# A change to a kernel

A Trainium2 kernel in raw Bass. Each change is traced through the code before it is run; then its result is given, and at the end why.

## The inputs

From the reference program:

~~~python
D_MODEL = 1024
BATCH = 1
SEQ = 512
DEPTH = 2
CTX_LEN = 256
GRID_W = 64
EPS = 1e-6
A_WIDTH = D_MODEL // 4
A_HEADS = 4
A_HEAD_DIM = A_WIDTH // A_HEADS
CHUNK = 128
B_WIDTH = D_MODEL // 2
B_HEADS = 4
B_V_DIM = B_WIDTH // B_HEADS
B_QK_DIM = B_V_DIM // 2
ROPE_AXIS_DIM = B_QK_DIM // 2
ROPE_THETA = 10000.0
Q_BLOCK = 128
C_WIDTH = D_MODEL // 4
C_CONV = 31
MIX_WIDTH = A_WIDTH + B_WIDTH + C_WIDTH
QK_COLS = B_HEADS * 2 * B_QK_DIM
COL_A = 0
COL_Q = COL_A + 2 * A_WIDTH
COL_K = COL_Q + QK_COLS
COL_V = COL_K + QK_COLS
COL_C = COL_V + B_WIDTH
IN_COLS = COL_C + 2 * C_WIDTH
D_FF = ((8 * D_MODEL // 3 + 127) // 128) * 128
FFN_CONV = 3
F32 = jnp.float32
HEAD_DIM = 64
A_HEADS_2 = 8
A_KV_HEADS = 2
A_GROUP = A_HEADS_2 // A_KV_HEADS
B_HEADS_2 = 8
NA_ROWS = 8
NA_COLS = 16
MLA_HEADS = 16
MLA_Q_LORA = 768
MLA_KV_LORA = 256
MLA_NOPE_DIM = 64
MLA_ROPE_DIM = 32
MLA_V_DIM = 64
D_FF_2 = 2816
CONV_WIDTH = 3
N_MOD = 6
DEEPNORM_ALPHA = (2 * DEPTH) ** 0.25
def setup_inputs(seed=0):
    out = dict(first_inputs(seed))
    for name, value in second_inputs(seed + 1).items():
        if name != "x":
            out[name + "_2"] = value
    return out
def setup_inputs(seed=0):
    import zlib
    import numpy as np
    out = dict(_drawn_inputs(seed))
    spreads = {}
    factors = {'ln_v_g': 3.447,
     'ln_v_b': 7.989,
     'b_s': 7.976,
     'q_norm_g': 6.572,
     'k_norm_g': 6.123,
     'subln_g': 2.703,
     'conv_b': 8.0,
     'ln_c_g': 4.355,
     'ln_c_b': 8.0,
     'ffn_conv_b': 5.193,
     'ctx_2': 8.0,
     'c_ctx_2': 4.069,
     'l0_q_gain_2': 8.0,
     'l0_k_gain_2': 8.0,
     'l0_rpb_2': 6.536,
     'l0_ln1_b_2': 2.817,
     'l0_conv_b_2': 8.0,
     'l0_ln2_b_2': 2.819,
     'l1_cq_gain_2': 8.0,
     'l1_ckv_gain_2': 8.0,
     'l1_w_uq_2': 5.805,
     'l1_ln1_b_2': 2.945,
     'l1_conv_b_2': 36.073,
     'l1_ln2_b_2': 2.876}
    for name, (base, spread) in spreads.items():
        noise = np.random.default_rng([zlib.crc32(name.encode()), seed]).standard_normal(out[name].shape)
        drawn = base * np.exp(spread * noise) if base else spread * noise
        out[name] = __import__('jax').numpy.asarray(drawn.astype(out[name].dtype))
    for name, factor in factors.items():
        out[name] = (out[name] * factor).astype(out[name].dtype)
    return out
~~~

## The kernel

This version passes the check below. Parts that the changes do not touch are left out, as marked.

~~~python
import math
from contextlib import ExitStack, contextmanager
import numpy as np
import concourse.bass as bass
from concourse import mybir
ALU = mybir.AluOpType
ACT = mybir.ActivationFunctionType
AX = mybir.AxisListType
F32 = mybir.dt.float32
F32R = mybir.dt.float32r
P = 128
D = 1024
DC = D // P
LAT, CTX = 512, 256
TOK = LAT + CTX
NTC = TOK // P
GRID_W = 64
EPS = 1e-6
FFC = 22
HFF = FFC // 2
# ... lines 21 to 43 left out
    row, col = (pos // GRID_W).astype(np.float32), (pos % GRID_W).astype(np.float32)
# ... lines 45 to 64 left out
        self.t0 = None
# ... lines 66 to 68 left out
def build(nc, d, out):
# ... lines 70 to 72 left out
        x.t0 = sum(y.n for y in lin)
        lin.append(x)
        return x
    layers = []
    for blk in range(2):
# ... lines 78 to 126 left out
    with ctx:
# ... lines 128 to 138 left out
        X = place("X", [P, DC, TOK])
        hh0 = at[0]
        HH = place("HH", [P, DC, TOK], F32R)
        HL = place("HL", [P, DC, TOK], F32R)
        big0 = at[0]
        BIG = place("BIG", [P, 22 * TOK])
        big = lambda c: BIG[:, c * TOK:(c + 1) * TOK]
# ... lines 146 to 158 left out
        TMP = [place(f"TMP{i}", [P, TOK]) for i in range(3)]
        CST = place("CST", [P, CONST_COLS])
        PCOL = place("PCOL", [P, 2, P])
        MODS = [place(f"MOD{i}", [P, 2, 48]) for i in range(2)]
        MUL = place("MUL", [P, 2, 2, DC])
# ... lines 164 to 166 left out
        LAM = SM[:, 0:8]
# ... lines 168 to 203 left out
        HLF = place("HLF", [P, DC, TOK], F32, hh0 + DC * TOK * 4)
# ... lines 205 to 219 left out
        PS = [bank(f"PS{i}") for i in range(4)]
        LIN = PS[0:2]
        STAT, AUX = PS[2], PS[3]
        biasd = nc.dram_tensor("bias_rows", (64, 120 * 32), F32, kind="Internal").ap()
        def sem(name):
            return ctx.enter_context(nc.semaphore(name))
        class S:
# ... lines 227 to 229 left out
            tile_free = sem("tile_free")
# ... lines 231 to 238 left out
            act_step = sem("act_step")
            dve_step = sem("dve_step")
# ... lines 241 to 264 left out
            mean_in = sem("mean_in")
            mean_done = sem("mean_done")
            centered = sem("centered")
# ... lines 268 to 270 left out
            alpha_done = sem("alpha_done")
            gains_ready = sem("gains_ready")
# ... lines 273 to 280 stand in the diff
            qk_ready = sem("qk_ready")
            mix_in = sem("mix_in")
            mix_hi = sem("mix_hi")
            mix_ready = sem("mix_ready")
# ... lines 285 to 315 left out
            squares = sem("squares")
# ... lines 317 to 350 left out
            def seen(self, sem, n=1, lag=0):
                self.taken[sem] = self.taken.get(sem, 0) + n
                return max(self.taken[sem] - lag, 0)
            def one(self, sem, at=None):
                if at is None:
                    self.made[sem] = self.made.get(sem, 0) + 1
                    at = self.made[sem]
                self.last = (sem, at)
                return 1
        PARAMS = {}
        for li, L in enumerate(layers):
# ... lines 362 to 388 left out
        def par(li, n, c=0, parts=slice(0, P)):
# ... lines 390 to 402 left out
        for half in range(2):
# ... lines 404 to 434 left out
        def norm_chunks(name):
            return {"G": (2, 3), "C": (16, 17)}.get(name) or (qk_chunk(name),)
        def norm_toks(name, T):
            return TOK if name[0] == "K" else T
        def par_bank(n):
# ... lines 440 to 445 stand in the diff
        MOD_ACC = AUX[:, 0:256]
        def mod_columns(n0, n1):
            return AUX[:, 256 + n0:256 + n1]
        lead_next = {x.t0 + x.n: y.lead for x, y in zip(lin, lin[1:])}
        def tiles(x, body):
            for j in range(x.n):
                body(j, x.t0 + j, j % 2)
        def up_place(up, j, s):
            return AUX if up.lead and j == 2 else LIN[s % 2]
# ... lines 455 to 478 left out
        def attention_groups(L):
            blk, l = L["blk"], L["l"]
# ... lines 481 to 510 left out
        before = dict(steps=0, rounds=0, act=0, dve=0, halves=0, pool=0, weighed=0)
# ... lines 512 to 628 left out
        for L in layers:
# ... lines 630 to 715 left out
                sp.wait_ge(S.tile_done, L["w_out"].t0 + 1)
# ... lines 717 to 730 left out
        def _(pool):
# ... lines 732 to 776 left out
            def fill_bias():
# ... lines 778 to 784 left out
                for row in range(64):
                    u, c = row // 16, query_cols(row // 16)[row % 16]
                    start = min(max(c - 8, 0), 48)
                    split = 16 - start % 16
                    block = start // 16 - u if u < 3 else start // 48
                    for b, a, n, k in ((block, 16 - split, split, 0), (block + 1, 0, 16 - split, split)):
# ... lines 791 to 799 stand in the diff
                    pool.wait_ge(S.rope_free, w.seen(S.rope_free))
                    load_rows(2 * li + 1)
# ... lines 802 to 807 left out
                    if blk == 1 and l == 0:
                        up = layers[li - 1]["ffn"][1][0]
                        pool.wait_ge(S.tile_done, up.t0 + up.n)
                        stage_tokens(d["ctx_2"][0], CTX // P, LAT // P)
# ... lines 812 to 817 stand in the diff
                    for n, dst in enumerate((COS0, SIN0)):
                        pool.dma_start(dst[:], d["ropes"][blk, n]).then_inc(S.rope_landed, 16)
# ... lines 820 to 824 left out
                elif l == 0:
                    for n, dst in enumerate((COS, SIN)):
# ... lines 827 to 841 stand in the diff
            return e, AUX[:, 896:896 + k], SM[:, 16 + 12 * (n % 2):16 + 12 * (n % 2) + k]
        def many(grp):
            return len(grp) >= 6
        @block.tensor
        def _(pe):
# ... lines 847 to 857 left out
            def tile(t, kc, toks, hi, lo, out=None, mid=None, chunk=None, spare=False):
                slot = t % 2
                pe.wait_ge(S.hi_ready, t + 1)
                if t >= 2 and not spare:
                    pe.wait_ge(S.tile_free, t if out is not None else t - 1)
# ... lines 863 to 903 left out
            def linear(x, hi, lo, also=None, ready=None, order=range(DC), mid=None, chunk=None, spare=False, between=None):
                def body(j, t, s):
                    if j < x.lead:
                        if j == 0:
                            lead(x, hi, lo, ready, order, between)
                    else:
                        tile(t, x.kc, x.toks[j], hi, lo, None, mid and (lambda: mid(j)), None if j else chunk, spare and j == 2)
                    if also:
                        also(j)
                tiles(x, body)
# ... lines 914 to 997 left out
            def rs_read():
                if w.taken.get(S.rs_free, 0):
                    pe.wait_ge(S.rs_free, w.taken[S.rs_free])
                if w.taken.get(S.inverse_ready, 0):
                    pe.wait_ge(S.inverse_ready, w.taken[S.inverse_ready])
            def norm_parts(toks, center, chunk, full=True, summed=False):
                def statistics(n, grp):
# ... lines 1005 to 1014 left out
                    if many(grp):
                        pe.wait_ge(S.sq_added, w.seen(S.sq_added, 1 if summed else len(grp) - 1))
                        squares = [TMP[2]]
                    else:
                        first = w.taken.get(S.sq_ready, 0)
                        pe.wait_ge(S.sq_ready, w.seen(S.sq_ready, len(grp)))
                        squares = [TMP[(first + k) % 2] for k in range(len(grp))]
# ... lines 1022 to 1038 left out
            def norm(groups, toks, center, chunk, full=True, summed=False):
                rs_read()
                statistics, broadcast = norm_parts(toks, center, chunk, full, summed)
                n0 = w.made.get(S.rs_done, 0)
# ... lines 1043 to 1047 left out
            def token_sums(T, o, part, first, last_part):
                for a, m in spans(T):
                    last = mm(o[:, a:a + m], ONES[:, 0:1].to_broadcast([P, P]), part[:, a:a + m], first, last_part)
                return last
            def rms_sums(T):
                rs_read()
# ... lines 1054 to 1072 stand in the diff
                for b in batches:
                    if before := w.seen(S.turn_free, 1, 2):
                        pe.wait_ge(S.turn_free, before)
                    ps = (STAT, AUX)[turns[0] % 2]
# ... lines 1077 to 1080 left out
            def turns_read():
                if positive(w.taken.get(S.turn_free, 0)):
                    pe.wait_ge(S.turn_free, w.taken.get(S.turn_free, 0))
# ... lines 1084 to 1217 left out
            for li, L in enumerate(layers):
                blk, l, T = L["blk"], L["l"], L["T"]
# ... lines 1220 to 1258 left out
                if blk == 0:
                    def also(j):
                        if j == 2:
                            pe.wait_ge(S.lam_exp, li + 1)
                        if li == 0:
                            first_modulation(j)
                        for job in END.get(j, ()):
                            mixer_job(li, L, job)
# ... lines 1267 to 1287 left out
                if blk == 0:
# ... lines 1289 to 1297 left out
                    def head_norm(n):
# ... lines 1299 to 1302 left out
                elif l == 0:
                    pe.wait_ge(S.tile_free, L["w_in"].t0 + 18)
# ... lines 1305 to 1307 left out
                else:
# ... lines 1309 to 1317 left out
                    linear(L["w_in"], HH, HL, None, S.h_ready, mid=latent_jobs)
                    q0, k0, v0 = L["heads"][0]
                    pe.wait_ge(S.cq_ready, w.seen(S.cq_ready, 2))
                    linear(k0, CKH, CKL)
                    query_sums(n0 + 1, range(6))
                    linear(v0, CKH, CKL)
                    query_spread(n0 + 1)
                    w.seen(S.mix_hi, 4 * 2 + 2)
                    linear(L["q_rope"], CQH, CQL, None, S.cq_ready, range(6))
# ... lines 1327 to 1341 stand in the diff
                            if j in (3, 5):
                                turn_rows(2 * li + 3 + (j - 3) // 2)
                            if j == 6 and li == 0:
                                lam_sums(lam_bank(1))
                    linear(dn, MH, ML, next_layer, chunk=pair_ready)
                if li < 3:
# ... lines 1348 to 1354 stand in the diff
                for j in range(LAT // P):
                    last = pe.transpose(OUT_BANKS[j][:, c * P:(c + 1) * P], X[:, c, j * P:(j + 1) * P], IDENT)
# ... lines 1357 to 1359 left out
        def _(act):
# ... lines 1361 to 1363 left out
            EPSB = LAM[:, 7:8]
# ... lines 1365 to 1367 left out
            def split(t, s, kc):
# ... lines 1369 to 1372 left out
                act.activation(SPH[slot][:, 0:kc, :], RAW[slot][:, 0:kc, :], ACT.Copy).then_inc(S.hi_ready, 1)
# ... lines 1374 to 1380 left out
            def linear(x, evac, early=None, ahead=False):
                def body(j, t, s):
                    if x.lead and j < 2:
                        split_next(t + 1)
                    elif t + 1 < n_tiles and not (x.lead and j == 2):
                        split_next(t)
                    if early:
                        early(j)
                    if ahead:
                        split_next(t + 1)
                    evac(j, t, x.t0 + s)
                    if j == x.n - 1 and lead_next.get(t + 1) and not ahead:
                        split_next(t + 1)
                tiles(x, body)
            def squares_with(x, T, also=None):
                def evac(j, t, s):
                    if also:
                        also(j, t, s)
                    act.wait_ge(S.tile_free, t + 1)
                    act.wait_ge(*w.last)
                    act.activation(TMP[(s - x.t0) % 2][:, 0:T], X[:, j, 0:T], ACT.Square)\
                        .then_inc(S.sq_part, w.one(S.sq_part))
# ... lines 1403 to 1417 left out
            def norm(groups, toks, chunk, dim, center=False, full=True, summed=False, ahead=None):
                def root():
                    column_root(toks, dim, full)
                for grp in groups:
# ... lines 1422 to 1426 left out
                    if many(grp):
                        for k, c in enumerate(grp):
                            if center:
                                act.wait_ge(S.centered, w.seen(S.centered))
                            if k > 2:
                                act.wait_ge(S.sq_added, w.taken.get(S.sq_added, 0) + k - 2)
                            act.wait_ge(*w.last)
                            act.activation(TMP[k % 2 if k else 2][:, 0:toks], chunk(c)[:, 0:toks], ACT.Square)\
# ... lines 1435 to 1441 left out
                    for c in grp:
                        if center:
                            act.wait_ge(S.centered, w.seen(S.centered))
# ... lines 1445 to 1465 stand in the diff
                    if c >= 2:
                        act.wait_ge(S.h_ready, lows + c - 1)
                    for n, (a, m) in enumerate(spans(T)):
                        act.wait_ge(*w.last)
                        act.activation(TMP[c % 2][:, a:a + m], X[:, c, a:a + m], ACT.Identity, scale=MUL[:, k, n, c:c + 1],
                                       bias=MODS[li % 2][:, n, 24 * k + c:24 * k + c + 1]).then_inc(S.act_step, w.one(S.act_step))
                    act.wait_ge(*w.last)
                    act.activation(HH[:, c, 0:T], TMP[c % 2][:, 0:T], ACT.Copy).then_inc(S.h_hi, w.one(S.h_hi))
            def residual_scale(c, T):
                act.wait_ge(*w.last)
                act.activation(X[:, c, 0:T], X[:, c, 0:T], ACT.Identity, scale=N2[:, c:c + 1], bias=N2[:, 8 + c:9 + c])\
# ... lines 1477 to 1501 left out
            def attention(A, L):
# ... lines 1503 to 1524 left out
                def exps(n, e):
# ... lines 1526 to 1529 left out
                    for b in range(len(blocks)):
                        ex, ps, top, total = A.probs(n, e, b), A.scores(n, e, b), top_col(n, e, b), sum_col(n, e, b)
# ... lines 1532 to 1582 left out
            for li, L in enumerate(layers):
                blk, l, T = L["blk"], L["l"], L["T"]
# ... lines 1585 to 1718 left out
                elif l == 0:
                    def evac(j, t, s):
                        c = L["order"][j]
                        act.wait_ge(S.tile_done, t + 1)
                        act.wait_ge(*w.last)
                        if c < 6:
                            act.activation(big(c), LIN[s % 2][:, 0:TOK], ACT.Copy).then_inc(S.tile_free, w.one(S.tile_free, t + 1))
                        else:
                            dst = VRAW[:, c - 14, :] if c >= 14 else big(c)
                            for cols, src in by_columns(LIN[s % 2][:, 0:TOK], c):
                                last = act.activation(shaped(dst[:, cols], src), src, ACT.Copy, scale=0.125 if 10 <= c < 14 else 1.0)
                            last.then_inc(S.tile_free, w.one(S.tile_free, t + 1))
                        i = j + 1 - QK_AT
                        if 0 <= i < 5:
                            if i >= 2:
                                act.wait_ge(S.norm_used, norms_end + i - 1)
                            act.wait_ge(*w.last)
                            act.activation(TMP[i % 2][:, :], big(QK_CHUNKS[i]), ACT.Square).then_inc(S.squares, 1)
# ... lines 1737 to 1748 left out
                else:
                    def evac(j, t, s):
                        if j < DC:
                            act.wait_ge(S.gains_ready, 2)
                            residual_scale(j, T)
                        act.wait_ge(S.tile_done, t + 1)
                        toks = L["w_in"].toks[j]
                        if j < 2:
                            act.wait_ge(*w.last)
                            act.activation(RCK[:, j, :], LIN[s % 2][:, 0:TOK], ACT.Copy)\
                                .then_inc(S.tile_free, w.one(S.tile_free, t + 1))
                        elif j == 2:
                            act.wait_ge(*w.last)
                            act.activation(KR[:, :], LIN[s % 2][:, 0:TOK], ACT.Copy)\
                                .then_inc(S.tile_free, w.one(S.tile_free, t + 1))
                        else:
                            k = j - 3
                            if k > 2:
                                act.wait_ge(S.sq_added, added + k - 2)
                            act.wait_ge(*w.last)
                            act.activation(TMP[k % 2 if k else 2][:, 0:LAT], LIN[s % 2][:, 0:LAT], ACT.Square)\
                                .then_inc(S.sq_part, w.one(S.sq_part))
                            act.wait_ge(*w.last)
                            act.activation(RCQ[:, k, :], LIN[s % 2][:, 0:LAT], ACT.Copy)\
                                .then_inc(S.tile_free, w.one(S.tile_free, t + 1))
                        if j == 1:
                            for c in range(2):
                                square_single(RCK[:, c, :], TOK)
                        if j == 4:
                            for c in range(2):
                                act.wait_ge(S.mix_in, w.seen(S.mix_in))
                                act.wait_ge(*w.last)
                                act.activation(CKH[:, c, :], RCK[:, c, :], ACT.Copy).then_inc(S.mix_hi, w.one(S.mix_hi))
# ... lines 1782 to 1787 left out
                    def to(dst, toks, scale=1.0):
                        def evac(j, t, s):
                            act.wait_ge(S.tile_done, t + 1)
                            src = LIN[t % 2][:, 0:toks]
                            if dst is None:
                                act.activation(VV, src.rearrange("p (a n) -> p a n", a=3), ACT.Copy).then_inc(S.tile_free, 1)
                            else:
                                act.activation(dst[j][:, :], src, ACT.Copy, scale=scale).then_inc(S.tile_free, 1)
# ... lines 1796 to 1803 left out
                    for c in range(6):
                        act.wait_ge(S.mix_in, w.seen(S.mix_in))
                        act.wait_ge(*w.last)
                        act.activation(CQH[:, c, :], RCQ[:, c, :], ACT.Copy).then_inc(S.mix_hi, w.one(S.mix_hi))
                    linear(L["q_rope"], to(QR, LAT, MLA_SCALE))
                    linear(q0, to(QN[0:1], LAT, MLA_SCALE))
                    attention(L["attention"], L)
                if li == 2:
                    for c in range(DC):
                        act.wait_ge(*w.last)
                        act.activation(X[:, c, 0:T], X[:, c, 0:T], ACT.Copy, scale=DEEPNORM_ALPHA)\
                            .then_inc(S.alpha_done, w.one(S.alpha_done))
# ... lines 1816 to 1829 stand in the diff
                for half in range(2):
                    up, dn = L["ffn"][half]
                    def silu_or_hi(j, t, s):
                        f = j // 2
                        if j % 2 == 0:
# ... lines 1835 to 1837 left out
                            act.activation(TMP[0][:, 0:T], up_place(up, j, s)[:, 0:T], ACT.Identity, scale=par(li, "fw", FFC + fc), bias=par(li, "fb", fc))\
# ... lines 1839 to 1851 left out
                        if blk == 1 and half == 0 and 4 <= j < 4 + DC:
                            act.wait_ge(S.gains_ready, (1, 3)[li - 2])
                            residual_scale(j - 4, T)
                    linear(up, silu_or_hi)
                    if half:
                        act.preload_act_table_set(LOG_EXP)
                    def row(j, t, s):
                        if half and li == 0 and j == 7:
# ... lines 1860 to 1870 stand in the diff
            for j, half in ((3, 0), (2, 1), (3, 1)):
                act.wait_ge(S.out_turned, half + 1)
                o, ps = out_half(j, half)
                act.activation(o, ps, ACT.Copy).then_inc(S.out_copied_act, 1)
        @block.vector
        def _(dve):
# ... lines 1877 to 1895 left out
            def linear(x, evac, begin=None):
                def body(j, t, s):
                    if begin:
                        begin(j)
                    if x.lead and j < 2:
                        split(t + 2, t % 2, kc_of[t + 2])
                    elif t + 1 < n_tiles and not (x.lead and j == 2):
                        split(t + 1, (t + 1) % 2, kc_of[t + 1])
                    evac(j, t, x.t0 + s)
                    if j == x.n - 1 and lead_next.get(t + 1):
                        split(t + 2, t % 2, kc_of[t + 2])
                tiles(x, body)
            def sum_squares(grp, toks, chunk, dim, center):
# ... lines 1909 to 1915 left out
                for k, c in enumerate(grp):
                    if center:
                        dve.wait_ge(*w.last)
                        dve.scalar_tensor_tensor(out=chunk(c)[:, 0:toks], in0=AUX[:, 0:toks], scalar=-1.0 / dim, in1=chunk(c)[:, 0:toks], op0=ALU.mult, op1=ALU.add)\
                            .then_inc(S.centered, w.one(S.centered))
# ... lines 1921 to 1923 left out
            def norm(groups, toks, chunk, dim, apply, center=False, full=True, summed=False):
                for n, grp in enumerate(groups):
                    if summed:
                        pass
                    elif many(grp):
                        sum_squares(grp, toks, chunk, dim, center)
                    elif center:
                        dve.wait_ge(S.mean_done, w.seen(S.mean_done))
                        for c in grp:
                            dve.wait_ge(*w.last)
                            dve.scalar_tensor_tensor(out=chunk(c)[:, 0:toks], in0=AUX[:, 0:toks], scalar=-1.0 / dim, in1=chunk(c)[:, 0:toks], op0=ALU.mult, op1=ALU.add)\
                                .then_inc(S.centered, w.one(S.centered))
                    apply_norm(apply, grp)
            def apply_norm(apply, grp):
                dve.wait_ge(S.rs_done, w.seen(S.rs_done))
# ... lines 1939 to 1953 stand in the diff
                    dve.wait_ge(*w.last)
# ... lines 1955 to 1960 stand in the diff
                        lo(c - 1)
                lo(DC - 1)
            def residual_gains(li, name):
                part, r = PARAMS[li][0][name]
                dve.wait_ge(*w.last)
                dve.tensor_scalar(N2[:], PCOL[:, part, r:r + 16], DEEPNORM_ALPHA, None, ALU.mult).then_inc(S.gains_ready, w.one(S.gains_ready))
            def fold_norm(li, k, g, b):
                for n in range(conds_of(li, 24 * k)):
                    scale, shift = MUL[:, k, n, :], MODS[li % 2][:, n, 24 * k:24 * k + 8]
                    dve.wait_ge(*w.last)
                    dve.tensor_tensor(FOLD[:], scale, b, ALU.mult).then_inc(S.dve_step, w.one(S.dve_step))
                    dve.wait_ge(*w.last)
                    dve.tensor_tensor(shift, shift, FOLD[:], ALU.add).then_inc(S.dve_step, w.one(S.dve_step))
                    dve.wait_ge(*w.last)
                    dve.tensor_tensor(scale, scale, g, ALU.mult).then_inc(S.dve_step, w.one(S.dve_step))
            def make_h(toks, normed, which, A, B, before=None):
                def lo(c):
                    dve.wait_ge(S.h_hi, w.seen(S.h_hi))
                    dve.wait_ge(*w.last)
                    if normed is not None:
                        sp = spans(toks)
                        for n, (a, k) in enumerate(sp):
                            done = S.h_ready if n == len(sp) - 1 else S.dve_step
# ... lines 1984 to 1989 left out
                for c in range(DC):
# ... lines 1991 to 1995 left out
                    for n, (a, k) in enumerate(sp):
                        done = S.h_mid if n == len(sp) - 1 else S.dve_step
# ... lines 1998 to 2020 left out
            def attention(A, L):
# ... lines 2022 to 2064 left out
                def invert(n, e):
# ... lines 2066 to 2068 left out
                    total, inverse = sum_col(n, e, 0, k), inverse_col(n, e, 0, k)
                    done = S.r_pool if A.weighed_by_pool(n, e) else S.dve_step
# ... lines 2071 to 2136 left out
                w.last = (S.pt_dve, A.end["dve"])
            def residual(x, which, T, summed=False, squared=False, then=None):
# ... lines 2139 to 2147 stand in the diff
                    for n, (a, k) in enumerate(sp):
                        g = MODS[li % 2][:, n, which * 8 + j:which * 8 + j + 1]
                        xc = X[:, j, a:a + k]
                        last = n == len(sp) - 1
                        dve.wait_ge(*w.last)
                        done = S.tile_free if last else S.dve_step
# ... lines 2154 to 2163 stand in the diff
                        dve.wait_ge(*w.last)
                        dve.tensor_tensor(TMP[2][:, 0:T], TMP[2][:, 0:T], TMP[(s - x.t0) % 2][:, 0:T], ALU.add)\
                            .then_inc(done, w.one(done))
                    if then:
                        then(j)
                linear(x, evac)
            dve.memset(LAM, EPS).then_inc(S.eps_ready, w.one(S.eps_ready))
            dve.wait_ge(S.par_turned, w.seen(S.par_turned))
            dve.tensor_copy(PCOL[:, 1, 0:32], AUX[:, 512:544]).then_inc(S.par_copied, w.one(S.par_copied))
# ... lines 2173 to 2181 left out
            def lam_products(li):
                for n in range(2):
                    done = S.lam_in if n else S.dve_step
                    dve.wait_ge(*w.last)
                    dve.tensor_tensor(LAM[:, n:n + 1], par(li, ("lq1", "lq2")[n]), par(li, ("lk1", "lk2")[n]), ALU.mult).then_inc(done, w.one(done))
# ... lines 2187 to 2201 left out
            def mod_sums(li, half, name, j):
                for m in blocks_with(li, half, name, j):
# ... lines 2204 to 2206 left out
                    for v in range(nv):
                        done = S.mod_summed if v == nv - 1 else S.dve_step
# ... lines 2209 to 2233 left out
            for li, L in enumerate(layers):
                blk, l, T = L["blk"], L["l"], L["T"]
# ... lines 2236 to 2261 left out
                if blk == 0:
# ... lines 2263 to 2272 left out
                    def conv(n_taps):
                        for k, c in taps[done_taps[0]:done_taps[0] + n_taps]:
# ... lines 2275 to 2282 left out
                            else:
                                sp = spans(T)
                                for n, (a, m) in enumerate(sp):
                                    o = a + (PAD if n else 0)
                                    done = S.conv_ready if c == 1 and n == len(sp) - 1 else S.dve_step
# ... lines 2288 to 2403 left out
                else:
# ... lines 2405 to 2440 left out
                    def rope_q(c):
                        dve.wait_ge(S.tile_free, L["q_rope"].t0 + c + 1)
# ... lines 2443 to 2452 left out
                if blk == 1:
                    dve.wait_ge(S.alpha_done, w.seen(S.alpha_done, DC))
                    residual_gains(li, "n1g")
                residual(L["w_out"], 2, T, blk == 1, blk == 0)
                dve.wait_ge(S.tile_free, L["w_out"].t0 + 8)
                dve.wait_ge(*w.last)
                dve.memset(SM[:, 8:9], 0.0).then_inc(S.x_done, w.one(S.x_done))
                if blk == 0:
# ... lines 2461 to 2467 stand in the diff
                    f0 = half * HFF
                    def gate_or_val(j, t, s):
# ... lines 2470 to 2472 left out
                        if j % 2 == 0:
# ... lines 2474 to 2476 left out
                            for k, da, sa in ((0, 1, 0), (2, 0, 1)):
                                sp = spans(T)
                                dve.wait_ge(*w.last)
                                for n, (a, m) in enumerate(sp):
                                    last = k == 2 and n == len(sp) - 1
                                    done = S.ffn_conv if last else S.dve_step
                                    dve.wait_ge(*w.last)
                                    dve.scalar_tensor_tensor(out=g[:, a + da:a + da + m - 1], in0=ps[:, a + sa:a + sa + m - 1], scalar=tap(k), in1=g[:, a + da:a + da + m - 1], op0=ALU.mult, op1=ALU.add)\
                                        .then_inc(done, w.one(done))
                            dve.wait_ge(*w.last)
                            dve.memset(SM[:, 14:15], 0.0).then_inc(S.tile_free, w.one(S.tile_free, t + 1))
# ... lines 2488 to 2502 left out
                    def next_layer(j):
# ... lines 2504 to 2506 left out
                        if j == 4:
                            if blk == 1:
# ... lines 2509 to 2511 left out
                                dve.tensor_copy(NEXT[:], PCOL[:, part, r:r + 16]).then_inc(S.dve_step, w.one(S.dve_step))
# ... lines 2513 to 2524 left out
                    if blk == 1 and half == 0:
                        dve.wait_ge(S.alpha_done, w.seen(S.alpha_done, DC))
                    residual(dn, 5, T, blk == 1 and half == 1, li == 0 and half == 1, next_layer)
                if li == 0:
                    lam_weight(1)
                dve.wait_ge(S.tile_free, L["ffn"][1][1].t0 + 8)
# ... lines 2531 to 2538 stand in the diff
                dve.wait_ge(S.out_turned, half + 1)
                o, ps = out_half(j, half)
                dve.tensor_copy(o, ps).then_inc(S.out_copied_dve, 1)
_OUT = (1, LAT, D)
# ... lines 2543 to 2561 left out
~~~

## The check

Each version is built for the chip and then run in the instruction-level simulator with its race detector on. The run must end, and the outputs must be finite and agree with the reference within bounds. A version can fail by a data race, a semaphore race, a deadlock, NaN or inf, wrong values, a read of memory that it has not written, or a refusal by the build. The simulator fills memory that was never written with NaN and refuses most reads of bytes that still belong to an earlier tile.

## Change 1, to the kernel above

~~~diff
--- before.py
+++ after.py
@@ -273,8 +273,12 @@
             token_var = sem("token_var")
             inverse_ready = sem("inverse_ready")
             sq_single = sem("sq_single")
-            pool_pair = sem("pool_pair")
-            dve_pair = sem("dve_pair")
+            squares_in = sem("squares_in")
+            token_squares = sem("token_squares")
+            shift_squared = sem("shift_squared")
+            shift_copied = sem("shift_copied")
+            shifted = sem("shifted")
+            var_ready = sem("var_ready")
             x_done = sem("x_done")
             turned = sem("turned")
             turn_free = sem("turn_free")
@@ -440,6 +444,10 @@
             return (AUX if n < 3 else STAT)[:, 512:1024]
         def lam_bank(li):
             return AUX[:, 0:2]
+        def square_place(x, c):
+            return (big if x.name == "w_out" else lambda k: HLF[:, k, :])(c % 7)
+        def shift_place(x):
+            return LIN[x.t0 % 2]
         squares_end, norms_end = 2 * len(SQUARES), 2 * len(NORMS)
         def inverse_place(li, name):
             return TMP[squares_at(li, name)[-1] % 2]
@@ -791,9 +799,10 @@
                         if n:
                             pool.dma_start(flat[row, b, :, a:a + n], rpb[:, start - c + 15 + k:start - c + 15 + k + n],
                                            allow_slow_non_contiguous=n == 1).then_inc(S.bias_made, 16)
-            def add_pair(T):
-                pool.wait_ge(S.sq_single, w.seen(S.sq_single, DC) - 3)
-                pool.tensor_tensor(HLF[:, 3, 0:T], HLF[:, 3, 0:T], HLF[:, 4, 0:T], ALU.add).then_inc(S.pool_pair, 1)
+            def shift_chunks(T):
+                pool.wait_ge(S.shift_copied, w.seen(S.shift_copied))
+                for c in range(2, DC):
+                    pool.tensor_tensor(X[:, c, 0:T], X[:, c, 0:T], HLF[:, 7, 0:T], ALU.add).then_inc(S.shifted, 1)
             for li, L in enumerate(layers):
                 blk, l = L["blk"], L["l"]
                 if li:
@@ -812,6 +821,8 @@
                     dn = layers[li - 1]["ffn"][1][1]
                     pool.wait_ge(S.mod_summed, 48 * li)
                     pool.wait_ge(S.tile_done, dn.t0 + dn.n)
+                    if li == 3:
+                        shift_chunks(TOK)
                 else:
                     pool.wait_ge(S.mod_done, 16)
                 if blk == 0:
@@ -827,15 +838,14 @@
                         pool.dma_start(dst[:], d["ropes"][blk, n]).then_inc(S.rope_landed, 16)
                 else:
                     pool.dma_start(RTB[:], d["ropes"][2].rearrange("n p t -> p n t")).then_inc(S.rope_landed, 16)
-                    add_pair(layers[li - 1]["T"])
                 if blk == 1 and l == 0:
                     pool.wait_ge(S.kv_in, w.seen(S.kv_in))
                     pool.dma_start(KSW[0:64, :], big(4)[64:128, :]).then_inc(S.swap_landed, 16)
                     pool.dma_start(KSW[64:128, :], big(4)[0:64, :]).then_inc(S.swap_landed, 16)
                 attention(L["attention"])
                 if blk == 1:
-                    add_pair(L["T"])
-            add_pair(LAT)
+                    shift_chunks(L["T"])
+            shift_chunks(LAT)
         def norm_cols(n, toks, full):
             e = 1 if full else 2
             k = toks // P * e
@@ -1054,19 +1064,21 @@
                 pe.wait_ge(S.sq_added, w.seen(S.sq_added))
                 token_sums(T, STAT, TMP[2], True, True).then_inc(S.token_var, 1)
                 w.seen(S.inverse_ready)
-            def layer_norm_sums(T):
-                rs_read()
+            def first_mean(T):
                 pe.wait_ge(S.mean_in, w.seen(S.mean_in))
                 token_sums(T, AUX, TMP[0], True, True).then_inc(S.mean_done, w.one(S.mean_done))
-                squared = w.taken.get(S.sq_single, 0)
-                w.seen(S.sq_single, DC)
-                for c in (0, 1, 2, 5):
-                    pe.wait_ge(S.sq_single, squared + c + 1)
-                    token_sums(T, STAT, HLF[:, c, :], c == 0, False)
-                pe.wait_ge(S.pool_pair, w.seen(S.pool_pair))
-                token_sums(T, STAT, HLF[:, 3, :], False, False)
-                pe.wait_ge(S.dve_pair, w.seen(S.dve_pair))
-                token_sums(T, STAT, HLF[:, 6, :], False, True).then_inc(S.token_var, 1)
+            def layer_norm_sums(x, T):
+                rs_read()
+                shift = shift_place(x)
+                pe.wait_ge(S.tile_free, x.t0 + 7)
+                pe.wait_ge(S.mean_in, w.seen(S.mean_in))
+                token_sums(T, shift, TMP[0], True, False)
+                pe.wait_ge(S.squares_in, w.seen(S.squares_in))
+                token_sums(T, STAT, TMP[2], True, False)
+                pe.wait_ge(S.centered, w.seen(S.centered, DC))
+                token_sums(T, shift, X[:, 7, :], False, True).then_inc(S.mean_done, w.one(S.mean_done))
+                pe.wait_ge(S.sq_single, w.seen(S.sq_single, DC))
+                token_sums(T, STAT, square_place(x, 7), False, True).then_inc(S.token_squares, 1)
                 w.seen(S.inverse_ready)
             def turn_chunks(batches):
                 rs_read()
@@ -1327,15 +1339,23 @@
                     linear(q0, CQH, CQL)
                     rs_read()
                     attention(L["attention"], L)
-                linear(L["w_out"], HH, HL, None, S.mix_ready, (0, 1, 6, 7, 2, 3, 4, 5), between=head_norm if blk == 0 else None)
+                def mean_after(j):
+                    if j == 2:
+                        first_mean(T)
+                linear(L["w_out"], HH, HL, mean_after if blk == 1 else None, S.mix_ready, (0, 1, 6, 7, 2, 3, 4, 5), between=head_norm if blk == 0 else None)
                 pe.wait_ge(S.tile_free, L["w_out"].t0 + 8)
-                (rms_sums if blk == 0 else layer_norm_sums)(T)
+                if blk == 0:
+                    rms_sums(T)
+                else:
+                    layer_norm_sums(L["w_out"], T)
                 for half in range(2):
                     up, dn = L["ffn"][half]
                     linear(up, HH, HL, None, S.h_ready, spare=up.lead)
                     def pair_ready(k):
                         pe.wait_ge(S.ffn_lo, w.seen(S.ffn_lo))
                     def next_layer(j):
+                        if blk == 1 and half and j == 2:
+                            first_mean(T)
                         if half and li < 3:
                             if j == 3:
                                 rs_read()
@@ -1348,7 +1368,7 @@
                     pe.wait_ge(S.par_copied, 2 * li + 5)
                 pe.wait_ge(S.tile_free, L["ffn"][1][1].t0 + 8)
                 if blk == 1:
-                    layer_norm_sums(T)
+                    layer_norm_sums(L["ffn"][1][1], T)
             rs_read()
             for c in range(DC):
                 pe.wait_ge(S.final_x, c + 1)
@@ -1445,21 +1465,34 @@
                         square_single(chunk(c), toks)
                     act.wait_ge(S.sq_used, w.taken[S.sq_used])
                     root()
-            def inverse_root(T):
-                act.wait_ge(S.token_var, w.seen(S.token_var))
+            def inverse_root(T, var):
                 act.wait_ge(*w.last)
-                act.activation(TMP[2][:, 0:T], STAT[:, 0:T], ACT.Ln, scale=1.0 / D, bias=EPSB).then_inc(S.act_step, w.one(S.act_step))
+                act.activation(TMP[2][:, 0:T], var[:, 0:T], ACT.Ln, scale=1.0 / D, bias=EPSB).then_inc(S.act_step, w.one(S.act_step))
                 act.wait_ge(*w.last)
                 act.activation(TMP[2][:, 0:T], TMP[2][:, 0:T], ACT.Exp, scale=-0.5).then_inc(S.inverse_ready, w.one(S.inverse_ready))
             def rms_inverse(T):
                 w.seen(S.sq_added)
-                inverse_root(T)
-            def layer_norm_inverse(T):
-                for c in range(DC):
-                    act.wait_ge(S.centered, w.seen(S.centered))
-                    act.wait_ge(*w.last)
-                    act.activation(HLF[:, c, 0:T], X[:, c, 0:T], ACT.Square).then_inc(S.sq_single, w.one(S.sq_single))
-                inverse_root(T)
+                act.wait_ge(S.token_var, w.seen(S.token_var))
+                inverse_root(T, STAT)
+            def square_centered(x, T, c):
+                act.wait_ge(S.centered, w.seen(S.centered))
+                act.wait_ge(*w.last)
+                act.activation(square_place(x, c)[:, 0:T], X[:, c, 0:T], ACT.Square).then_inc(S.sq_single, w.one(S.sq_single))
+            def squares_behind(x, T, also=None):
+                def evac(j, t, s):
+                    if also:
+                        also(j, t, s)
+                    for c in {4: (0, 1), 5: (2, 3, 4), 6: (5,), 7: (6,)}.get(j, ()):
+                        square_centered(x, T, c)
+                return evac
+            def layer_norm_inverse(x, T):
+                shift = shift_place(x)
+                square_centered(x, T, 7)
+                act.wait_ge(S.mean_done, w.seen(S.mean_done, 2))
+                act.activation(TMP[1][:, 0:T], shift[:, 0:T], ACT.Square, scale=D ** -0.5).then_inc(S.shift_squared, 1)
+                act.activation(HLF[:, 7, 0:T], shift[:, 0:T], ACT.Copy, scale=-1.0 / D).then_inc(S.shift_copied, 1)
+                act.wait_ge(S.var_ready, w.seen(S.var_ready))
+                inverse_root(T, TMP[2])
             def make_h_normed(T, li, k):
                 for c in range(DC):
                     act.wait_ge(S.h_mid, w.seen(S.h_mid))
@@ -1816,14 +1849,14 @@
                 if blk == 0:
                     linear(L["w_out"], squares_with(L["w_out"], T))
                 else:
-                    linear(L["w_out"], lambda j, t, s: None)
+                    linear(L["w_out"], squares_behind(L["w_out"], T))
                 act.wait_ge(S.x_done, w.seen(S.x_done))
                 w.toks = T
                 if blk == 0:
                     rms_inverse(T)
                     make_h(shift_of(1))
                 else:
-                    layer_norm_inverse(T)
+                    layer_norm_inverse(L["w_out"], T)
                     lows = 8 * (2 * li + 1)
                     make_h_normed(T, li, 1)
                 act.preload_act_table_set(SILU)
@@ -1860,11 +1893,13 @@
                             lam_exp()
                     if li == 0 and half == 1:
                         linear(dn, squares_with(dn, T, row))
+                    elif half:
+                        linear(dn, squares_behind(dn, T, row) if blk == 1 else row)
                     else:
                         linear(dn, row)
                 if blk == 1:
                     act.wait_ge(S.x_done, w.seen(S.x_done))
-                    layer_norm_inverse(T)
+                    layer_norm_inverse(L["ffn"][1][1], T)
             for c in range(DC):
                 act.wait_ge(S.final_mid, c + 1)
                 act.activation(X[:, c, 0:LAT], X[:, c, 0:LAT], ACT.Identity, scale=par(3, "n2g", c), bias=par(3, "n2b", c)).then_inc(S.final_x, 1)
@@ -1939,15 +1974,48 @@
                 apply(grp, STAT)
                 dve.wait_ge(*w.last)
                 dve.memset(SM[:, 15:16], 0.0).then_inc(S.rs_free, w.one(S.rs_free))
-            def center_chunks(T):
-                dve.wait_ge(S.mean_done, w.seen(S.mean_done))
-                for c in range(DC):
-                    dve.wait_ge(*w.last)
-                    dve.scalar_tensor_tensor(out=X[:, c, 0:T], in0=AUX[:, 0:T], scalar=-1.0 / D, in1=X[:, c, 0:T], op0=ALU.mult, op1=ALU.add)\
-                        .then_inc(S.centered, w.one(S.centered))
-                dve.wait_ge(S.sq_single, w.seen(S.sq_single, DC))
-                dve.tensor_tensor(HLF[:, 6, 0:T], HLF[:, 6, 0:T], HLF[:, 7, 0:T], ALU.add).then_inc(S.dve_pair, w.one(S.dve_pair))
+            def center_chunk(c, T):
+                dve.wait_ge(*w.last)
+                dve.scalar_tensor_tensor(out=X[:, c, 0:T], in0=AUX[:, 0:T], scalar=-1.0 / 256, in1=X[:, c, 0:T], op0=ALU.mult, op1=ALU.add)\
+                    .then_inc(S.centered, w.one(S.centered))
+            def add_up(o, a, b, done):
+                dve.wait_ge(*w.last)
+                dve.tensor_tensor(o, a, b, ALU.add).then_inc(done, w.one(done))
+            def center_behind(x, T, j):
+                total, squares = TMP[0][:, 0:T], TMP[2][:, 0:T]
+                if j == 1:
+                    add_up(total, X[:, 0, 0:T], X[:, 1, 0:T], S.mean_in)
+                if j == 3:
+                    dve.wait_ge(S.mean_done, w.seen(S.mean_done))
+                for c in {3: (0, 1), 4: (2, 3, 4), 5: (5,), 6: (6,), 7: (7,)}.get(j, ()):
+                    center_chunk(c, T)
+                if j == 5:
+                    add_up(total, X[:, 2, 0:T], X[:, 3, 0:T], S.dve_step)
+                    add_up(total, total, X[:, 4, 0:T], S.dve_step)
+                    dve.wait_ge(S.sq_single, w.seen(S.sq_single, 4))
+                    add_up(squares, square_place(x, 0)[:, 0:T], square_place(x, 1)[:, 0:T], S.dve_step)
+                    for c in (2, 3):
+                        add_up(squares, squares, square_place(x, c)[:, 0:T], S.dve_step)
+                if j == 6:
+                    for c in (5, 6):
+                        add_up(total, total, X[:, c, 0:T], S.mean_in if c == 6 else S.dve_step)
+                    for c in (4, 5, 6):
+                        dve.wait_ge(S.sq_single, w.seen(S.sq_single))
+                        add_up(squares, squares, square_place(x, c)[:, 0:T], S.squares_in if c == 6 else S.dve_step)
+            def finish_mean(x, T):
+                w.seen(S.sq_single)
+                w.seen(S.mean_done)
+                dve.wait_ge(S.shift_squared, w.seen(S.shift_squared))
+                dve.wait_ge(S.token_squares, w.seen(S.token_squares))
+                dve.wait_ge(*w.last)
+                dve.tensor_tensor(TMP[2][:, 0:T], STAT[:, 0:T], TMP[1][:, 0:T], ALU.subtract).then_inc(S.var_ready, w.one(S.var_ready))
+                dve.wait_ge(S.shift_copied, w.seen(S.shift_copied))
+                for c in range(2):
+                    dve.tensor_tensor(X[:, c, 0:T], X[:, c, 0:T], HLF[:, 7, 0:T], ALU.add).then_inc(S.dve_step, w.one(S.dve_step))
                 dve.wait_ge(S.inverse_ready, w.seen(S.inverse_ready))
+            def mean_finished(c):
+                if c >= 2:
+                    dve.wait_ge(S.shifted, w.seen(S.shifted))
             def make_h_normed(T):
                 def lo(c):
                     dve.wait_ge(S.h_hi, w.seen(S.h_hi))
@@ -1955,6 +2023,7 @@
                     dve.tensor_tensor(HL[:, c, 0:T], TMP[c % 2][:, 0:T], HH[:, c, 0:T].bitcast(F32), ALU.subtract)\
                         .then_inc(S.h_ready, w.one(S.h_ready))
                 for c in range(DC):
+                    mean_finished(c)
                     dve.wait_ge(*w.last)
                     dve.tensor_tensor(X[:, c, 0:T], X[:, c, 0:T], TMP[2][:, 0:T], ALU.mult).then_inc(S.h_mid, w.one(S.h_mid))
                     if c:
@@ -2139,9 +2208,6 @@
                 if squared:
                     dve.wait_ge(*w.last)
                     dve.memset(TMP[2][:, 0:T], 0.0).then_inc(S.dve_step, w.one(S.dve_step))
-                if summed:
-                    dve.wait_ge(*w.last)
-                    dve.memset(TMP[0][:, 0:T], 0.0).then_inc(S.dve_step, w.one(S.dve_step))
                 def evac(j, t, s):
                     dve.wait_ge(S.tile_done, t + 1)
                     sp = spans(T)
@@ -2154,10 +2220,7 @@
                         dve.scalar_tensor_tensor(out=xc, in0=LIN[s % 2][:, a:a + k], scalar=g, in1=xc, op0=ALU.mult, op1=ALU.add)\
                             .then_inc(done, w.one(done, t + 1 if last else None))
                     if summed:
-                        done = S.mean_in if j == DC - 1 else S.dve_step
-                        dve.wait_ge(*w.last)
-                        dve.tensor_tensor(TMP[0][:, 0:T], TMP[0][:, 0:T], X[:, j, 0:T], ALU.add)\
-                            .then_inc(done, w.one(done))
+                        center_behind(x, T, j)
                     if squared:
                         done = S.sq_added if j == DC - 1 else S.dve_step
                         dve.wait_ge(S.sq_part, w.seen(S.sq_part))
@@ -2461,7 +2524,7 @@
                     dve.wait_ge(S.inverse_ready, w.seen(S.inverse_ready))
                     make_h(T, TMP[2], 1, A(1), B(1))
                 else:
-                    center_chunks(T)
+                    finish_mean(L["w_out"], T)
                     make_h_normed(T)
                 for half in range(2):
                     up, dn = L["ffn"][half]
@@ -2531,8 +2594,9 @@
                 if blk == 1:
                     dve.wait_ge(*w.last)
                     dve.memset(SM[:, 8:9], 0.0).then_inc(S.x_done, w.one(S.x_done))
-                    center_chunks(T)
+                    finish_mean(L["ffn"][1][1], T)
             for c in range(DC):
+                mean_finished(c)
                 dve.wait_ge(*w.last)
                 dve.tensor_tensor(X[:, c, 0:LAT], X[:, c, 0:LAT], TMP[2][:, 0:LAT], ALU.mult).then_inc(S.final_mid, w.one(S.final_mid))
             for j, half in ((0, 0), (1, 0), (2, 0), (0, 1), (1, 1)):
~~~

### Trace

1. Hunks in order.
- Semaphores: `pool_pair` and `dve_pair` go; `squares_in`, `token_squares`, `shift_squared`, `shift_copied`, `shifted`, `var_ready` come.
- `square_place`: `big(c % 7)` or `HLF[:, c % 7]`. `shift_place`: `LIN[x.t0 % 2]`.
- Pool: `add_pair` becomes `shift_chunks` (X chunks 2..7 += `HLF[:, 7]`), called four times.
- PE: `first_mean` (TMP[0] into AUX) after tile 2; `layer_norm_sums` sums into `shift` and STAT.
- ACT: squares issued inside the linear; `layer_norm_inverse` writes TMP[1], `HLF[:, 7]`, TMP[2].
- DVE: `center_behind`, `finish_mean`, `mean_finished`; the TMP[0] memset and the running sum go.

2. Arithmetic. The first centring subtracts m0 = sum(X0+X1)/256. Chunks 0 and 1 then sum to zero per token, so `shift` = sum of centred chunks 2..7 = s. `Square` with `scale=D ** -0.5` gives s²/D. STAT − s²/D is D·variance, and `Ln` scales by 1/D. `HLF[:, 7]` = −s/D finishes the mean. The values agree with a layer norm.

3. Semaphore counts per norm.
- `mean_in`: DVE makes 2 (j=1, and j=6 at c=6); PE takes 2.
- `mean_done`: PE makes 2; DVE sees 1+1; ACT sees 2.
- `centered`: 2+3+1+1+1 = 8; ACT takes 7+1; PE takes 8.
- `sq_single`: ACT makes 8; DVE sees 4+3+1; PE sees 8.
- `shifted`: 6 made, 6 taken. Pool calls: li=2 after attention, start of li=3 (TOK), li=3 after attention, the end (LAT). That is four norms.
The counts match. The removed `w.seen(S.sq_single, DC)` of the pool has no other printed user.

4. Deadlock in the linear? ACT body j runs `split_next`, then the squares. At ACT j=4, tile 5 is split before the wait on `centered` 0,1, which DVE makes at evac 3. Evac 3 needs tile 3 and `mean_done`. PE issues `first_mean` after tile 2 and waits on `mean_in` from DVE evac 1, which needs only tile 1. DVE evac 5 waits for squares 0..3; ACT j=5 makes 2,3,4 after DVE evac 4. DVE evac 6 waits for square 6, made at ACT j=7, after `split_next` for tile 8. That split needs its slot free from tile 6 on PE, already done, if the left-out wait is on PE progress. DVE body 7 splits after evac 6. Lines 1369–1372 and 1374–1380 are left out. No cycle shows in the printed lines.

5. TMP[0]. The write at j=1 is read by `first_mean`. The overwrite at j=5 follows the DVE wait on `mean_done` at j=3. The PE read in `layer_norm_sums` precedes `mean_done` #2, which ACT awaits before `make_h_normed` writes TMP[0]. In the down linear, TMP[0] was last used by the gate path of `up`; tile 1 of `dn` follows `ffn_lo`, and the removed memset wrote there even earlier. Closed.

6. TMP[2]. DVE writes it at j=5 and 6; PE reads after `squares_in`; `finish_mean` overwrites after `token_squares`, which rides on a later matmul. The Trainium skill, PSUM — Partial Sum Buffer, states that matmuls complete in program order. ACT's `Ln` waits on `var_ready`. Ordered.

7. Square places. In `w_out`, HL is an operand, so `big` is used; those chunks held attention data, finished before the `w_out` squares. Square 7 goes to place 0, read by DVE at j=5. ACT waits on `centered` 7, made at DVE j=7 after the `w.last` chain. For `dn`, HL was read by `up`, complete before `dn` tile 3. `c % 7` stops at 6, so `HLF[:, 7]` stays free of squares.

8. PSUM banks. `shift` = `LIN[x.t0 % 2]` is the slot with s even, tile 6 in the printed `tiles`. PE waits `tile_free` t0+8 before the call, so both LIN are evacuated. `start` is set on the first TMP[0] matmul per span and the last part accumulates with no other group in those banks. ACT alone reads `shift`. The next linear writes LIN after `h_hi`, which follows `inverse_ready` on ACT. At the end of layer 2, the next `w_in` also follows `h_hi`.

9. AUX at the end of `dn` with `half`. `first_mean` writes `AUX[:, 0:T]` at j=2, and DVE reads it through j=7. In `next_layer` for li=2, `turn_rows` runs at j=3 and j=5 into `par_bank(n)` = `(AUX if n < 3 else STAT)[:, 512:1024]`, with n = 7, 8, so STAT. `MOD_ACC` and `mod_columns` also lie in AUX (0:256 and above). Whether a modulation job runs during that `dn` is in left-out lines. STAT at 512:1024 is then rewritten by `token_sums(T, STAT, ...)`; the wait `par_copied, 2 * li + 5` stands before the call.

10. `HLF[:, 7]` lifetime. ACT writes it after `mean_done` #2, after all `w_out` tiles read HL. Pool reads it for chunks 2..7. DVE `lo(7)` writes `HL[:, 7]` after `mean_finished(7)` has seen all six increments, and `lo(c)` for lower c touches other chunks. Pool instructions here read the same partitions they write, in different chunks. `shifted` comes from one engine. For the end of layer 2, the next `make_h` is in partly left-out lines. The `shift_chunks(TOK)` increments of that norm need a taker: the printed `make_h_normed(T)` of DVE calls `mean_finished`, and ACT's version with `k` suggests it serves k=0 too. Consistent with step 3.

11. X reads against the shift writes. Pool writes X[2..7] after `shift_copied`. Readers: DVE sums (before `mean_in`), PE's read of `X[:, 7]` (before `mean_done`), ACT squares. Square 7 reads `X[:, 7]` on ACT; then come `act.wait_ge(S.mean_done, ...)`, the `Square` into TMP[1], and the `Copy` that raises `shift_copied`. Neither of those two has `act.wait_ge(*w.last)`. Does anything prove square 7 complete when `shift_copied` fires? `mean_done` #2 depends on `centered` only; PE waits on `sq_single` after that matmul. Squares 0..6 are covered through `squares_in`, square 7 is not. Pool's write of `X[:, 7]` rests on the FIFO of ACT alone. The same skill page calls the ScalarE queue strict FIFO and says engine-attached increments fire on completion, so the later increment follows the earlier instruction's read. A write after a read across such an increment is ordered by that statement.

12. DVE neighbours in `finish_mean`. The two adds on X0 and X1 carry no `w.last` wait; they touch different chunks and follow the `var_ready` instruction, which waited on the chain. `make_h_normed` at c=0 waits `w.last`, the second add's `dve_step` value, which counts both. TMP[1] is written by ACT after `mean_done`, read by DVE before `var_ready`, rewritten by ACT after `inverse_ready`.

13. Legality. Pool operands are SBUF. The subtract has one PSUM input. Matmul operands are fp32 SBUF. Four more semaphores are a small growth.

14. Weighing. Counts, values and operands hold. The riskiest access is the pool write of `X[:, 7]` against ACT's square 7, closed by `pool.wait_ge(S.shift_copied, ...)` on a later instruction of the same FIFO queue; AUX sharing in step 9 is the next risk. No fault is certain from the printed lines, so a pass is forecast, with a data race as the likeliest alternative.

Verdict before the run: it passes the check (chance of passing: 57 in 100).

### Result

The version passed the check. It also gave the right result on a Trainium2 chip.

## Why change 1 passed

A near version failed with a data race:

~~~text
PsumBankConflict: PSUM bank conflict (core 0): DVE READ(PS0) and the earlier Activation READ(PS0) both use PSUM bank 0, partitions 0-31, and nothing orders them: the earlier instruction is Activation instruction #1074 and engine DVE is only synchronized with Activation instructions through #1071.
Prior Instruction I-24376 : ACT Activation out=[dt.float32@HLF_114_set+5376:[[6144, 128], [1, 768]]] in=[dt.float32@PS0_set:[[1024, 128], [1, 768]], 0, -0.0009765625, 0] func=ActivationFunctionType.Copy  update:S[shift_copied]++1
[cut]
~~~

From that version to this one:

~~~diff
--- before.py
+++ after.py
@@ -2005,14 +2005,12 @@
             def finish_mean(x, T):
                 w.seen(S.sq_single)
-                dve.wait_ge(S.mean_done, w.seen(S.mean_done))
+                w.seen(S.mean_done)
+                dve.wait_ge(S.shift_squared, w.seen(S.shift_squared))
+                dve.wait_ge(S.token_squares, w.seen(S.token_squares))
+                dve.wait_ge(*w.last)
+                dve.tensor_tensor(TMP[2][:, 0:T], STAT[:, 0:T], TMP[1][:, 0:T], ALU.subtract).then_inc(S.var_ready, w.one(S.var_ready))
+                dve.wait_ge(S.shift_copied, w.seen(S.shift_copied))
                 for c in range(2):
-                    if c:
-                        dve.wait_ge(S.shift_squared, w.seen(S.shift_squared))
-                        dve.wait_ge(S.token_squares, w.seen(S.token_squares))
-                        dve.wait_ge(*w.last)
-                        dve.tensor_tensor(TMP[2][:, 0:T], STAT[:, 0:T], TMP[1][:, 0:T], ALU.subtract).then_inc(S.var_ready, w.one(S.var_ready))
-                    dve.wait_ge(*w.last)
-                    dve.scalar_tensor_tensor(out=X[:, c, 0:T], in0=shift_place(x)[:, 0:T], scalar=-1.0 / D, in1=X[:, c, 0:T], op0=ALU.mult, op1=ALU.add)\
-                        .then_inc(S.dve_step, w.one(S.dve_step))
+                    dve.tensor_tensor(X[:, c, 0:T], X[:, c, 0:T], HLF[:, 7, 0:T], ALU.add).then_inc(S.dve_step, w.one(S.dve_step))
                 dve.wait_ge(S.inverse_ready, w.seen(S.inverse_ready))
             def mean_finished(c):
~~~

The weakest place is the PSUM tile `shift_place(x)`. After `mean_done`, ScalarE reads it twice: the `Square` into TMP[1] and the `Copy` into `HLF[:, 7]`. The Trainium skill, PSUM — Partial Sum Buffer, states that two engines on one bank and quadrant collide even when both only read. The message applies the same rule.

In the near version VectorE also read the tile, through `in0=shift_place(x)[:, 0:T]`, and never waited on `shift_copied`. The message names that pair: a DVE read of PS0 against the `Copy` that raises `shift_copied`. Its scale is −0.0009765625 = −1/1024, and its offset 5376 = 7 × 768 is `HLF[:, 7]`. The copy is Activation #1074, and DVE was synchronized only through #1071. The DVE read is likely the `c = 0` one, which had only `mean_done` and `w.last` before it. The `shift_squared` wait before `c = 1` does not cover the copy either.

This version removes the second reader. `dve.tensor_tensor(X[:, c, 0:T], X[:, c, 0:T], HLF[:, 7, 0:T], ALU.add)` takes the shift from SBUF, and `dve.wait_ge(S.shift_copied, w.seen(S.shift_copied))` orders it after the write. The only PSUM read left in `finish_mean` is STAT, a different tile, behind `token_squares`. Keeping the PSUM read behind a `shift_copied` wait: not run.

The trace in hindsight. Step 8 decided it with "ACT alone reads `shift`", but it cited no rule on colliding readers, and step 14 ranked another access as riskiest.

Step 11 is false in "`mean_done` #2 depends on `centered` only": that matmul also follows waits on `tile_free`, `mean_in` and `squares_in`. Its conclusion stands, as none covers square 7.

The pass settles that the checker accepts the pool write of `X[:, 7]` behind `shift_copied`, the AUX sharing of step 9, and the `shifted` increments of `shift_chunks(TOK)`, whose taker step 10 left open. The cited page gives ScalarE queue order, not completion order.

Steps 4, 5, 7, 9 and 10 rested partly on left-out lines: `split_next`, the gate path, earlier use of `big`, `turn_rows`, and a guessed k=0 caller.

To carry over. When a change makes a matmul result in PSUM feed both ScalarE and VectorE, list every reader of that bank after the producer's semaphore. A shared wait on the producer does not order two engines' reads of one bank and quadrant, so order one after the other's last read, for example by a wait that covers it, or let it take an SBUF copy behind that copy's semaphore.
